# A change to a kernel

A Trainium2 kernel in raw Bass. Each change is traced through the code before it is run; then its result is given, and at the end why.

## The inputs

From the reference program:

~~~python
D_MODEL = 1024
BATCH = 1
SEQ = 256
DEPTH = 2
GRID_W = 64
CTX_LEN = 256
N_DIFF_HEADS = 6
DIFF_HEAD_DIM = 64
DIFF_V_DIM = 2 * DIFF_HEAD_DIM
N_FOURIER_GROUPS = 4
FOURIER_GROUP_DIM = 64
ATTN_QK_W = N_DIFF_HEADS * 2 * DIFF_HEAD_DIM
ATTN_V_W = N_DIFF_HEADS * DIFF_V_DIM
FOURIER_W = N_FOURIER_GROUPS * FOURIER_GROUP_DIM
EVEN_IN_W = 2 * ATTN_QK_W + ATTN_V_W + FOURIER_W
EVEN_MIX_W = ATTN_V_W + FOURIER_W
CONV_K = 3
N_EXPERTS = 16
EC_CAPACITY_FACTOR = 2
D_EXPERT = 1024
ROPE_BASE = 10000.0
Q_BLOCK = 128
EPS = 1e-6
N_EVEN = (DEPTH + 1) // 2
N_ODD = DEPTH // 2
DEPTH_2 = 1
N_MEM = 256
MIX_WIDTH = D_MODEL
M_HEADS = 4
M_WIDTH = MIX_WIDTH // 2
M_DV = M_WIDTH // M_HEADS
M_DK = M_DV // 2
CONV_K_2 = 4
CHUNK = 64
F_BIAS_LO = 3.0
F_BIAS_HI = 6.0
A_HEADS = 4
A_DV = 128
A_WIDTH = A_HEADS * A_DV
Q_LORA = 256
KV_LORA = 128
NOPE_DIM = 128
ROPE_DIM = 64
A_QK = NOPE_DIM + ROPE_DIM
ROPE_THETA = 10000.0
IN_COLS = sum(IN_SPLITS)
X_HEADS = 4
X_HD = 128
def setup_inputs(seed=0):
    out = dict(first_inputs(seed))
    for name, value in second_inputs(seed + 1).items():
        if name != "x":
            out[name + "_2"] = value
    return out
def setup_inputs(seed=0):
    import zlib
    import numpy as np
    out = dict(_drawn_inputs(seed))
    spreads = {}
    factors = {'norm_mix': 3.496,
     'norm_ffn': 4.217,
     'attn_q_norm': 8.0,
     'attn_k_norm': 8.0,
     'lam_k1': 4.058,
     'lam_q2': 4.459,
     'lam_k2': 6.682,
     'attn_subln': 5.81,
     'norm_mix_g_2': 2.934,
     'conv_b_2': 5.713,
     'b_igate_2': 197.112,
     'm_out_g_2': 29.011,
     'cq_norm_g_2': 7.738,
     'ckv_norm_g_2': 4.293,
     'qk_norm_q_2': 6.693,
     'qk_norm_k_2': 7.789,
     'a_out_g_2': 18.761,
     'norm_x_g_2': 8.0,
     'norm_mem_g_2': 8.0,
     'xq_norm_g_2': 8.0,
     'xk_norm_g_2': 8.0,
     'norm_ffn_g_2': 13.04}
    for name, (base, spread) in spreads.items():
        noise = np.random.default_rng([zlib.crc32(name.encode()), seed]).standard_normal(out[name].shape)
        drawn = base * np.exp(spread * noise) if base else spread * noise
        out[name] = __import__('jax').numpy.asarray(drawn.astype(out[name].dtype))
    for name, factor in factors.items():
        out[name] = (out[name] * factor).astype(out[name].dtype)
    return out
~~~

## The kernel

This version passes the check below. Parts that the changes do not touch are left out, as marked.

~~~python
from contextlib import ExitStack
import numpy as np
import concourse.bass as bass
from concourse import mybir
ALU = mybir.AluOpType
ACT = mybir.ActivationFunctionType
AX = mybir.AxisListType.X
F32 = mybir.dt.float32
F32R = mybir.dt.float32r
I32 = mybir.dt.int32
P = 128
D = 1024
SEQ = 256
TT = SEQ // P
KD = D // P
EPS = 1e-6
NEXP = 16
CAP = 2 * SEQ // NEXP
UNIT = 2048
SLOTS = 12
HD = 6
# ... lines 22 to 63 left out
    step = (np.arange(0, 64, 2, dtype=np.float32) / np.float32(64)).astype(np.float32)
# ... lines 65 to 79 left out
class Signal:
    def __init__(self, sem):
        self.sem, self.given, self.taken = sem, 0, {}
    def give(self, ins):
        self.given += 1
        ins.then_inc(self.sem, 1)
        return self.given
    def take(self, eng, n=1):
        self.taken[eng.engine] = self.taken.get(eng.engine, 0) + n
        eng.wait_ge(self.sem, self.taken[eng.engine])
# ... lines 90 to 95 left out
def weight_units(w):
# ... lines 97 to 106 left out
    def ada(l, ch):
        rows(f"ada{l}.{ch}", w["ada_w"][l][:, ch * D:(ch + 1) * D], 0, 4)
# ... lines 109 to 149 left out
def build(nc, w, out):
    ctx = ExitStack()
    with ctx:
        def sb(name, shape, dt=F32):
            return ctx.enter_context(nc.sbuf_tensor(name, shape, dt))
        def sem(name):
            return ctx.enter_context(nc.semaphore(name))
# ... lines 157 to 161 left out
        xn = sb("xn", [P, TT, D])
        hT = sb("hT", [P, KD, SEQ])
# ... lines 164 to 167 left out
        ada_col = sb("ada_col", [P, 3, 4, KD])
        gain = sb("gain", [P, 2, 3, KD])
        gate = sb("gate", [P, D])
        router = sb("router", [P, 2, KD, 32])
# ... lines 172 to 178 left out
        def carve(base, kb, *shape, parts=P):
            n = int(np.prod(shape))
            at = int(kb * 256)
            v = base[0:parts, at:at + n]
            if len(shape) == 1:
                return v
            names = "abcd"[:len(shape)]
            return v.rearrange(f"p ({' '.join(names)}) -> p {' '.join(names)}",
                               **{c: s for c, s in zip(names, shape)})
        S = scratch[:, :]
        XN = xn[:, :, :].rearrange("p t d -> p (t d)")
        HT = hT[:, :, :].rearrange("p k s -> p (k s)")
# ... lines 191 to 200 left out
        ident = tab("ident")
# ... lines 202 to 225 left out
        k0T, q0T = carve(S, 32, HD, 512), carve(S, 44, HD, SEQ)
        spec, w0T = carve(S, 50, 2, 2, SEQ), carve(S, 6, 2, 4, P)
        tmp_a, tmp_b = carve(XN, 0, 768), carve(XN, 3, 768)
        probs0 = carve(XN, 0, 2, 2, 512)
# ... lines 230 to 236 stand in the diff
        comb = carve(S, 29, SEQ)
        y_s = carve(S, 30, 256)
        aff = carve(S, 35, TT, NEXP)
        affT = carve(S, 36, 2, SEQ, parts=16)
        chosen, order = carve(S, 38, SEQ, parts=16), carve(S, 39, SEQ, parts=16)
# ... lines 242 to 248 stand in the diff
        vm, og = carve(S, 9, TT, 4, 129), carve(S, 14, TT, 512)
        cq, ckv = carve(S, 18, TT, 256), carve(S, 20, TT, 128)
# ... lines 251 to 253 left out
        qmT, kmT = carve(S, 39, 4, SEQ, parts=64), carve(S, 43, 4, SEQ, parts=64)
        kaT, qaT = carve(S, 47, 4, SEQ), carve(XN, 0, 4, SEQ)
        qrT, krT = carve(GT, 0, 4, SEQ, parts=64), carve(S, 51, SEQ, parts=64)
# ... lines 257 to 264 left out
        SR = scratch_split[:, :]
        h_hi, h_lo = carve(SR, 8, KD, SEQ), carve(SR, 16, KD, SEQ)
        h1_hi, h1_lo = carve(SR, 34, KD, SEQ), carve(SR, 42, KD, SEQ)
        zg_hi, zg_lo = carve(SR, 0, KD, SEQ), carve(SR, 8, KD, SEQ)
        hid = carve(S, 0, 2, 2, SEQ)
# ... lines 270 to 276 stand in the diff
        loads = {n: sem(f"load_{n}") for n in ("table", "ident", "x", "ctx", "rows", "cond", "ada", "ada1.0", "ada1.1", "ada1.2", "small", "mem", "qk_maps")}
        stored = sem("stored")
        v_step, s_step, p_step = Signal(sem("v_step")), Signal(sem("s_step")), Signal(sem("p_step"))
        signals = {}
        def sig(name):
            if name not in signals:
                signals[name] = Signal(sem(name))
            return signals[name]
        place, turns, nxt, ada_open = {}, [0] * 8, [0], [True]
        def tile(pe, name, bank=None):
            if bank is None:
                if nxt[0] % 8 == 7 and ada_open[0]:
                    nxt[0] += 1
                bank = nxt[0] % 8
                nxt[0] += 1
            if turns[bank]:
                pe.wait_ge(free[bank], turns[bank])
            turns[bank] += 1
            assert name not in place, name
            place[name] = (bank, turns[bank])
            return banks[bank]
        def done(name, ins):
            ins.then_inc(full[place[name][0]], 1)
        def product(eng, name):
            b, n = place[name]
            eng.wait_ge(full[b], n)
            return banks[b]
        def copied(eng, name):
            b, n = place[name]
            eng.wait_ge(free[b], n)
        def empty(eng, name, ins):
            b, n = place[name]
            ins.then_inc(free[b], 1)
            eng.wait_ge(free[b], n)
# ... lines 311 to 338 left out
        mem_raw, mem_n, memT = carve(spare[0], 0, TT, D), carve(spare[1], 0, TT, D), carve(spare[2], 0, KD, SEQ)
# ... lines 340 to 343 left out
                   for p, at in enumerate((TAIL, 0))]
        unit_parts_read = ({}, {})
# ... lines 346 to 352 stand in the diff
        def slot(pe, key, *shape):
            q, filled, _ = seating(seat[key])
# ... lines 355 to 358 left out
        def unit_done(key, ins):
            reads[0] += 1
            ins.then_inc(unit_read, 1)
            release[seat[key]] = (unit_read, reads[0])
        def unit_done_with(key, name):
            b, n = place[name]
# ... lines 365 to 371 stand in the diff
        act_turned, actT_ready = sem("act_turned"), sem("actT_ready")
        y_ready, combined = sem("y_ready"), sem("combined")
        def pair_cols(k):
            return slice(256 * (k // 2) + k % 2, 256 * (k // 2) + 256, 2)
        def pe_turn_rows(pe, name, src, n=KD, paired=False):
            for b in range(n // 2):
                T = tile(pe, f"{name}.{b}")
                for i in range(4):
                    k, t = 2 * b + i // 2, i % 2
# ... lines 381 to 390 stand in the diff
                        copied(pe, f"{need}.{(k - ks[0]) // 2}")
                    mm = nc.tensor.matmul(T[:, t * 256:t * 256 + width], lhs[:, k, t * P:(t + 1) * P],
                                          W[:, k, :], start=(k == ks[0]), stop=(k == ks[-1]))
            done(name, mm)
            if last:
                unit_done_with(key, name)
        def pe_turned(pe, key, name, rhs, kk, need=None):
# ... lines 398 to 467 left out
        def pe_split_unit(pe, p, n):
            sig("w_split").take(pe)
            release[seat[SPLIT_ORDER[p][n]]] = (sig("w_split").sem, sig("w_split").taken[pe.engine])
            return [z[n % 2].rearrange("p (k n) -> p k n", k=KD) for z in w_parts[p]]
        def pe_turned_split(pe, p, n, name, h, bank=None):
# ... lines 473 to 479 left out
                        mm = nc.tensor.matmul(T[:, m * SEQ:(m + 1) * SEQ], wt[:, k, m * P:(m + 1) * P],
                                              ht[:, k, :], start=(k + i == 0), stop=(k == KD - 1 and i == 2))
# ... lines 482 to 490 stand in the diff
                        mm = nc.tensor.matmul(T[:, t * 256:t * 256 + 256], ht[:, k, t * P:(t + 1) * P],
                                              wt[:, k, :], start=(k + i == 0), stop=(k == KD - 1 and i == 2))
# ... lines 493 to 508 stand in the diff
                mm = nc.tensor.matmul(T[:, t * NEXP:(t + 1) * NEXP], lg_parts[:, t * P:(t + 1) * P], tab("fold"),
                                      start=True, stop=True)
            done(f"lgn{l}", mm)
            sig("aff_ready").take(pe)
            T = tile(pe, f"affT{l}", bank=0)
            for t in range(TT):
                mm = nc.tensor.transpose(T[0:16, t * P:(t + 1) * P], aff[:, t, :], ident)
            done(f"affT{l}", mm)
            T = tile(pe, f"gate{l}.5", bank=2)
            done(f"gate{l}.5", nc.tensor.matmul(T[:, 0:256], tab("spread"), ada_rows[l][2][:, 1, :],
                                                start=True, stop=True))
            for b in range(4):
                tile(pe, f"moe_acc{l}.{b}", bank=4 + b)
            sig("order_ready").take(pe)
            T = tile(pe, f"ord{l}", bank=1)
            for t in range(TT):
# ... lines 525 to 530 stand in the diff
                product(pe, f"moe_acc{l}.{b}")
# ... lines 532 to 542 stand in the diff
                        if k % 2 == 0:
                            W, there_sem, count = expert_unit(l, e, 4 * m + k // 2)
# ... lines 545 to 551 stand in the diff
                            mm.then_inc(MOE_READ, 1)
                pe.wait_ge(rep_ready, e + (e0 + 1))
                for t in range(TT):
                    mm = nc.tensor.transpose(TR[:, 256 + t * P:256 + (t + 1) * P],
                                             w_rep[:, t, :, :].rearrange("p j c -> p (j c)"), ident)
                mm.then_inc(rep_turned, 1)
                pe.wait_ge(act_ready, e + (e0 + 1))
# ... lines 559 to 561 left out
                pe.wait_ge(actT_ready, e + (e0 + 1))
# ... lines 563 to 572 left out
                pe.wait_ge(comb_ready, e + (e0 + 1))
                pe.wait_ge(y_ready, e + (e0 + 1))
# ... lines 575 to 586 left out
        def pe_turn_rows_after(pe, name, src=None, paired=False):
            sig("xn_ready").take(pe)
            sig("xn2_ready").take(pe)
            pe_turn_rows(pe, name, xn if src is None else src, paired=paired)
        def load_ada_bias(eng, l, c, load):
            src = w["ada_b"][l].rearrange("(c j n) -> j c n", c=6, j=4)[:, 2 * c:2 * c + 2, :]
            for j in range(4):
                eng.dma_start(ada_rows[l][c][32 * j:32 * j + 32, :, :],
                              src[j:j + 1].to_broadcast([32, 2, 256])).then_inc(load, 16)
        @block.tensor
        def _(pe):
            pe.wait_ge(loads["ident"], 16)
            pe.wait_ge(loads["cond"], 32)
# ... lines 600 to 607 left out
            pe.wait_ge(loads["rows"], 16 * (len(ROWS) + 1))
# ... lines 609 to 638 left out
            def fourier(part):
                if part < 2:
                    copied(pe, "in0.9")
                    pe.wait_ge(loads["table"], 16)
# ... lines 643 to 703 left out
                    weigh0(i - 2)
            pe_ada_cols(pe, 1, 0)
# ... lines 706 to 721 stand in the diff
                    pe_turned_split(pe, 0, n, f"{part}.{u}", (h1_hi, h1_lo))
# ... lines 723 to 729 stand in the diff
            for u in range(2):
                pe_turned(pe, ("in2", u), f"in2.{u}", hT, KD, need="n2" if u == 0 else None)
            for u in range(2, 8):
                pe_natural(pe, ("in2", u), f"in2.{u}", hT, KD, 256 if u < 7 else 192)
# ... lines 734 to 787 left out
            pe.wait_ge(loads["qk_maps"], 32)
# ... lines 789 to 854 left out
            for u in range(4):
                pe_natural(pe, ("out2", u), f"out2.{u}", hT, KD, 256, ks=range(4, KD),
                           need="oaT" if u == 0 else None)
# ... lines 858 to 880 left out
            for n, (name, u) in enumerate(FF_ORDER):
                if name == "ff1":
                    pe_turned_split(pe, 1, n, f"ff1.{u}", (h_hi, h_lo), bank=u % 4)
                else:
                    sig("w_split").take(pe)
                    release[seat[(name, u)]] = (sig("w_split").sem, sig("w_split").taken[pe.engine])
# ... lines 887 to 901 left out
        ss = stat(12)
# ... lines 903 to 907 left out
        pieces = stat(8).rearrange("p (t n) -> p t n", t=2)
        soft = stat(4)
# ... lines 910 to 918 left out
        def modulation(l, sub):
            c = (2 * l, 1, 2 * l)[sub]
            return lambda k: (gain[:, l, sub, k:k + 1], ada_col[:, c, 2 * (sub // 2), k:k + 1])
# ... lines 922 to 924 left out
        def _(v):
            V = nc.vector
            def step(ins):
                v_step.give(ins)
                v.wait_ge(v_step.sem, v_step.given)
            def give(name, ins):
                sig(name).give(ins)
                v.wait_ge(sig(name).sem, sig(name).given)
            def bc(ap, shape):
                return ap.to_broadcast(shape)
            def rms(stats, parts, last=None):
                for a, n, width in parts:
                    ins = V.tensor_scalar(stats[:, a:a + n], stats[:, a:a + n], 1.0 / width, EPS, ALU.mult, ALU.add)
                    if (a, n, width) != parts[-1]:
                        step(ins)
                give("mean_ready", ins)
                sig("root_ready").take(v)
                tot = sum(n for _, n, _ in parts)
                ins = V.reciprocal(stats[:, 0:tot], stats[:, 0:tot])
                if last is None:
                    step(ins)
                else:
                    give(last, ins)
            def norm_rows(src, dst, stats=ss, parts=None):
                sig("squares_ready").take(v)
                if parts:
                    step(V.tensor_reduce(stats[:, 0:2], pieces[:, :, 0:parts], AX, ALU.add))
                rms(stats, [(0, 2, D)], "scale_ready")
                give("xn_ready", V.tensor_scalar(dst[:, 0, :], src[:, 0, :], stats[:, 0:1], None, ALU.mult))
            def turned(name, dst, mod, tiles, k0=0):
                for b in tiles:
                    T = product(v, f"{name}.{b}")
                    for i in range(2):
                        k = k0 + 2 * b + i
                        g, s = mod(k)
                        ins = V.tensor_scalar(dst[:, k, :], T[:, i * SEQ:(i + 1) * SEQ], g, s, ALU.mult,
                                              *(() if s is None else (ALU.add,)))
                    empty(v, f"{name}.{b}", ins)
# ... lines 963 to 986 left out
            def ada(l, c):
                T = product(v, f"ada{l}.{c}")
                row = ada_rows[l][c]
                empty(v, f"ada{l}.{c}", V.tensor_tensor(row, T[:, :].rearrange("p (a n) -> p a n", a=2), row, ALU.add))
            def ada_cols(l, n):
# ... lines 992 to 997 left out
                for c, sub in (((0, 0), (1, 1)) if n == 0 and l == 0 else ((0, 2 * n),)):
                    out_, scale = gain[:, l, sub, :], ada_col[:, 2 * l + c, 2 * n + 1, :]
                    own = vcol("norm_mix", 8 * l, 8)
                    if n == 1:
                        out_, scale = (z.rearrange("p (u a) -> p a u", a=2) for z in (out_, scale))
                        own = ffn_gain[:, :, 4 * l:4 * l + 4]
                    ins = V.scalar_tensor_tensor(out=out_, in0=scale, scalar=1.0, in1=own, op0=ALU.add, op1=ALU.mult)
# ... lines 1005 to 1010 stand in the diff
                        buf, parts = part
                        copied(v, f"{parts}.{u}")
                        buf = buf[:, :, u * 256:(u + 1) * 256]
                        if gated is None:
# ... lines 1015 to 1028 stand in the diff
                        empty(v, f"{name}.{u}", ins)
# ... lines 1030 to 1046 stand in the diff
                give("aff_ready", V.tensor_tensor(aff, lg_n, bc(soft[:, 0:2].unsqueeze(2), [P, 2, 16]), ALU.mult))
                T = product(v, f"affT{l}")
                empty(v, f"affT{l}", V.tensor_copy(affT[:, 0, :], T[0:16, 0:SEQ]))
                for r in range(CAP // 8):
# ... lines 1051 to 1057 left out
                def take(e, n):
                    rank = bc(tab("rank").unsqueeze(1), [P, n, CAP])
                    for t in range(TT):
                        ins = V.tensor_tensor(take_p[:, t, e:e + n, :],
                                              bc(order_n[:, t, e:e + n].unsqueeze(2), [P, n, CAP]), rank, ALU.is_equal)
                        if t == 0:
                            step(ins)
# ... lines 1065 to 1082 stand in the diff
                                                  bc(aff[:, t, :].unsqueeze(2), [P, NEXP, CAP]), ALU.mult)
                        step(ins)
                    if not first:
                        v.wait_ge(rep_turned, e + e0)
# ... lines 1087 to 1089 left out
                    v.wait_ge(rep_turned, e + (e0 + 1))
                    if not first:
                        v.wait_ge(combined, e * 4 + 4 * e0)
                    V.tensor_copy(comb, banks[1][:, 256:512]).then_inc(comb_ready, 1)
                    v.wait_ge(silu_ready, e + (e0 + 1))
                    v.wait_ge(MOE_READ, e * 12 + (12 * e0 + 8))
                    if not first:
                        v.wait_ge(act_turned, e + e0)
                    V.tensor_tensor(act_s, banks[0][:, 256:512], silu_s, ALU.mult).then_inc(act_ready, 1)
                    v.wait_ge(MOE_READ, e * 12 + (12 * e0 + 12))
                    V.tensor_tensor(y_s, banks[3][:, 0:256], gate[:, 0:256], ALU.mult).then_inc(y_ready, 1)
# ... lines 1101 to 1103 left out
                if l == 1:
                    v.wait_ge(loads["mem"], 16)
                    norm_rows(mem_raw, mem_n, ss_ctx)
                for b in range(4):
                    v.wait_ge(combined, 4 * (e0 + NEXP - 1) + b + 1)
                    xs_ = x[:, :, b * 256:(b + 1) * 256]
# ... lines 1110 to 1119 left out
            v.wait_ge(loads["x"], 16)
            norm_rows(x, xn)
            v.wait_ge(loads["ctx"], 16)
            norm_rows(ctx_raw, ctx_n, ss_ctx)
            v.wait_ge(loads["ada"], 192)
# ... lines 1125 to 1131 left out
            for u in range(9):
# ... lines 1133 to 1138 left out
                if u == 2:
                    v.wait_ge(loads["small"], 16 * N_SMALL)
# ... lines 1141 to 1147 left out
                if u == 2:
                    v.wait_ge(loads["table"], 16)
# ... lines 1150 to 1177 left out
            for i in range(2 * HD + 3):
                if i in (5, 10):
                    v.wait_ge(loads[f"ada1.{i // 5 - 1}"], 64)
# ... lines 1181 to 1193 left out
            for t in range(TT):
                o3 = o0[:, t, :].rearrange("p (h d) -> p h d", d=P)
                group_norm(o3, HD, P, tmp_a.rearrange("p (h d) -> p h d", d=P), ss, 0)
                rms(ss, [(0, HD, P)])
                ins = V.tensor_tensor(o3, o3, bc(ss[:, 0:HD].unsqueeze(2), [P, HD, P]), ALU.mult)
                if t == 0:
# ... lines 1200 to 1205 stand in the diff
            ada_cols(1, 1)
            rest_of_weights(0, 0)
            turned("n1", hT, modulation(1, 0), (0, 2))
            for half in (slice(0, 4), slice(4, 8)):
                copied(v, f"n1.{half.start // 2 + 1}")
                sig("h_hi").take(v)
                give("h_split", V.tensor_tensor(h1_lo[:, half, :], hT[:, half, :], h1_hi[:, half, :], ALU.subtract))
            rest_of_weights(0, 1)
            for n in range(4):
                rest_of_weights(0, n + 2)
            V.memset(cu[:, :, 0:1], 0.0)
            step(V.memset(cu[:, :, SEQ + 1:SEQ + 2], 0.0))
            for u in range(4):
                copied(v, f"conv_c.{u}")
                T = product(v, f"conv_u.{u}")[:, :].rearrange("p (t n) -> p t n", t=2)
# ... lines 1221 to 1223 left out
                for k in (2 * u, 2 * u + 1):
                    step(V.tensor_scalar(zc[:, k, :], cu[:, k, 0:SEQ], vcol("conv_w", k), None, ALU.mult))
                    for i in (1, 2):
                        step(V.scalar_tensor_tensor(out=zc[:, k, :], in0=cu[:, k, i:i + SEQ],
                                                    scalar=vcol("conv_w", 8 * i + k), in1=zc[:, k, :],
                                                    op0=ALU.mult, op1=ALU.add))
            for u in range(4):
                T = product(v, f"conv_b.{u}")[:, :].rearrange("p (t n) -> p t n", t=2)
                empty(v, f"conv_b.{u}", V.tensor_tensor(zg[:, 2 * u:2 * u + 2, :], T, zc[:, 2 * u:2 * u + 2, :], ALU.mult))
                sig("zg_hi").take(v)
                give("zg_split", V.tensor_tensor(zg_lo[:, 2 * u:2 * u + 2, :], zg[:, 2 * u:2 * u + 2, :],
                                                 zg_hi[:, 2 * u:2 * u + 2, :], ALU.subtract))
# ... lines 1236 to 1241 stand in the diff
            ang, kf = trig_t[:, 0, :, :], trig_t[:, 1, :, :]
            step(V.tensor_copy(pos_f, pos_i[:, :]))
# ... lines 1244 to 1246 left out
            step(V.tensor_scalar(kf, ang, 1.0 / (2 * PI), 12582912.0, ALU.mult, ALU.add))
            step(V.tensor_scalar(kf, kf, -12582912.0, None, ALU.add))
# ... lines 1249 to 1457 left out
            for b in range(4):
                t, n = b // 2, b % 2
                T = product(v, f"ff2.{b}")
                xs_ = x[:, t, n * 512:(n + 1) * 512]
                give("out_ready", V.tensor_tensor(xs_, xs_, T[:, :], ALU.add))
        @block.scalar
        def _(s):
            A = nc.scalar
            def step(ins):
                s_step.give(ins)
                s.wait_ge(s_step.sem, s_step.given)
            def squares(src, junk, stats=ss):
                for t in range(TT):
                    ins = A.activation(junk[:, t, :], src[:, t, :], ACT.Square, accum_out=stats[:, t:t + 1])
                sig("squares_ready").give(ins)
                scaled(src, junk, stats)
            def scaled(src, dst, stats):
                roots(stats, 2)
                sig("scale_ready").take(s)
# ... lines 1477 to 1485 stand in the diff
                        copied(s, f"{updated}.{i}")
                        copied(s, f"{updated}.{i + 1}")
                    n = D // parts
                    for t, c in ([(0, i), (1, i)] if parts == 4 else [(i % 2, i // 2)]):
# ... lines 1490 to 1495 stand in the diff
                sig("root_ready").give(A.activation(stats[:, 0:n], stats[:, 0:n], ACT.Sqrt))
            def turned(name, dst, mod, tiles, k0=0):
                for b in tiles:
                    T = product(s, f"{name}.{b}")
                    for i in range(2):
                        k = k0 + 2 * b + i
                        g, sh = mod(k)
                        src = T[:, i * SEQ:(i + 1) * SEQ]
                        if sh is None:
                            ins = A.activation(dst[:, k, :], src, ACT.Copy, scale=g)
                        else:
                            ins = A.activation(dst[:, k, :], src, ACT.Identity, bias=sh, scale=g)
                    empty(s, f"{name}.{b}", ins)
            def gate_out(l, ch):
                for n in range(2):
# ... lines 1511 to 1524 stand in the diff
                load_table(ACT.Silu)
# ... lines 1526 to 1531 stand in the diff
                    A.activation(silu_s, banks[0][:, 0:256], ACT.Silu).then_inc(silu_ready, 1)
                    s.wait_ge(act_turned, e + (e0 + 1))
                    A.copy(actT.rearrange("p b c -> p (b c)"), banks[1][:, 0:256]).then_inc(actT_ready, 1)
                expert(0)
                with s.Fori(1, NEXP) as e:
                    expert(e)
                if l == 1:
                    s.wait_ge(loads["mem"], 16)
                    s.wait_ge(MOE_READ, 12 * (2 * NEXP - 1) + 2)
# ... lines 1541 to 1547 left out
            s.dma_start(cond_rows[0:8, :], w["c"].rearrange("a (k p) -> (a k) p", p=P)).then_inc(loads["cond"], 16)
            s.dma_start(cond_rows[8:16, :], w["c_ctx"].rearrange("(k p) -> k p", p=P)).then_inc(loads["cond"], 16)
            s.dma_start(ident, w["constants"][:, 0:P]).then_inc(loads["ident"], 16)
            s.dma_start(x[:, :, :], w["x"][0].rearrange("(t p) d -> p t d", p=P)).then_inc(loads["x"], 16)
            s.dma_start(ctx_raw, w["ctx"][0].rearrange("(t p) d -> p t d", p=P)).then_inc(loads["ctx"], 16)
# ... lines 1553 to 1558 left out
            s.wait_ge(loads["x"], 16)
            squares(x, xn)
            s.wait_ge(loads["ctx"], 16)
# ... lines 1562 to 1564 left out
            s.dma_start(table[:, rest], w["constants"][:, rest]).then_inc(loads["table"], 16)
# ... lines 1566 to 1630 left out
            s.wait_ge(MOE_READ, 12 * NEXP)
# ... lines 1632 to 1763 left out
        def _(g):
            for name, a in ROW_SOURCES(w).items():
                at, n = ROWS[name]
                g.dma_start(vec_rows[at:at + n, :], a).then_inc(loads["rows"], 16)
            g.dma_start(ffn_rows, w["norm_ffn"].rearrange("l (u q) -> (l u) q", q=SEQ)).then_inc(loads["rows"], 16)
# ... lines 1769 to 1786 left out
            for dst, src in small:
                g.dma_start(dst, src, allow_slow_non_contiguous=True).then_inc(loads["small"], 16)
# ... lines 1789 to 1794 left out
            for i, name in enumerate(("wq_m_2", "wk_m_2")):
                g.dma_start(wqk_m[:, i, :, :], w[name][0].rearrange("h d e -> d h e"),
                            allow_slow_non_contiguous=True).then_inc(loads["qk_maps"], 16)
        @block.sync
        def _(sp):
# ... lines 1800 to 1805 left out
            sp.wait_ge(loads["cond"], 32)
            sp.wait_ge(loads["ident"], 16)
            for item in units:
                if item in ("moe0", "moe1"):
                    l = int(item[-1])
                    g0, e0 = seat[item], NEXP * l
                    mats = [w[n][l] for n in ("moe_w_gate", "moe_w_up", "moe_w_down")]
                    def load_expert(e, s):
                        rows = mats[s // 4][e, (s % 4) * 256:(s % 4 + 1) * 256, :] if isinstance(e, int) else \
# ... lines 1815 to 1817 left out
                    for s in range(SLOTS):
                        room(g0 + s)
# ... lines 1820 to 1826 stand in the diff
                    for s in range(4, SLOTS):
                        sp.wait_ge(MOE_READ, 12 * e0 + s - 3)
                        load_expert(1, s)
                    for s in range(SLOTS):
                        sp.wait_ge(MOE_READ, 12 * e0 + (9 + s if s < 4 else 13 + s))
                        load_expert(2, s)
                    with sp.Fori(3, NEXP) as e:
                        for s in range(SLOTS):
                            sp.wait_ge(MOE_READ, e * 12 + (12 * (e0 - 1) + s + 1))
# ... lines 1836 to 1838 left out
                    if l == 1:
                        sp.wait_ge(*release[g0 + SLOTS * (NEXP - 1)])
# ... lines 1841 to 1847 left out
                sp.dma_start(ring[:, q, 0:a * b].rearrange("p (a b) -> p a b", a=a),
                             src if len(src.shape) == 3 else src.unsqueeze(1)).then_inc(landed[q], 16)
            sp.wait_ge(sig("out_ready").sem, 4)
            sp.dma_start(out[0].rearrange("(t p) d -> p t d", p=P), x[:, :, :]).then_inc(stored, 16)
            sp.wait_ge(stored, 16)
def _two_pi():
    rest, parts = 2 * np.pi, []
# ... lines 1855 to 1893 left out
~~~

## The check

Each version is built for the chip and then run in the instruction-level simulator with its race detector on. The run must end, and the outputs must be finite and agree with the reference within bounds. A version can fail by a data race, a semaphore race, a deadlock, NaN or inf, wrong values, a read of memory that it has not written, or a refusal by the build. The simulator fills memory that was never written with NaN and refuses most reads of bytes that still belong to an earlier tile.

## Change 1, to the kernel above

~~~diff
--- before.py
+++ after.py
@@ -230,7 +230,7 @@
         o0 = carve(S, 0, TT, 768)
         part0 = carve(S, 32, TT, D)
         take_p, take_w = carve(S, 16, TT, NEXP, CAP), carve(S, 20, TT, NEXP, CAP)
-        xs = carve(S, 24, KD, CAP)
+        xs = carve(S, 24, 2, P)
         w_rep = carve(S, 25, TT, 4, CAP)
         silu_s, act_s = carve(S, 26, 256), carve(S, 27, 256)
         actT = carve(S, 28, 2, P)
@@ -242,7 +242,12 @@
         order_n = carve(S, 40, TT, NEXP)
         lg_n = carve(S, 40.5, TT, NEXP)
         lg_parts = carve(S, 41, SEQ)
-        extra = [carve(S, 42, UNIT), carve(S, 8, UNIT), carve(S, 0, UNIT), carve(HT, 0, UNIT)]
+        low, mid, high, turned_tile = carve(S, 0, UNIT), carve(S, 8, UNIT), carve(S, 42, UNIT), carve(HT, 0, UNIT)
+        extra = [[high, low, turned_tile, mid], [high, mid, low, turned_tile]]
+        xT = [carve(S, 8, KD, SEQ), hT]
+        rbias = carve(S, 16.5, NEXP)
+        xg_s = carve(S, 31, 256)
+        take_one = carve(S, 32, TT, CAP)
         cgT, cu = carve(S, 0, KD, SEQ), carve(S, 8, KD, SEQ + 2)
         zc, zg = carve(S, 17, KD, SEQ), carve(S, 25, KD, SEQ)
         u_pad, ucT = carve(S, 0, 4, SEQ + 3), carve(S, 5, 4, SEQ)
@@ -270,7 +275,7 @@
         hid_hi, hid_lo = carve(SR, 24, 2, 2, SEQ), carve(SR, 28, 2, 2, SEQ)
         banks = [ctx.enter_context(nc.psum_tensor(f"bank{b}", [P, 512], F32)) for b in range(8)]
         landed = [sem(f"landed{s}") for s in range(SLOTS)]
-        extra_landed = [sem(f"extra_landed{i}") for i in range(len(extra))]
+        extra_landed = [sem(f"extra_landed{i}") for i in range(4)]
         unit_read = sem("unit_read")
         full = [sem(f"full{b}") for b in range(8)]
         free = [sem(f"free{b}") for b in range(8)]
@@ -346,7 +351,7 @@
         release = {}
         def expert_unit(l, e, s):
             if isinstance(e, int) and e == 1 and s < 4:
-                return extra[s], extra_landed[s], 16 * (l + 1)
+                return extra[l][s], extra_landed[s], 16 * (l + 1)
             i = s if isinstance(e, int) and e == 0 else (s + TAIL) % SLOTS
             q, filled = seats[seat[f"moe{l}"] + i][:2]
             return ring[:, q, :], landed[q], e * 16 + 16 * (filled - (1 if i >= TAIL and not isinstance(e, int) else 0))
@@ -365,7 +370,8 @@
             release[seat[key]] = (full[b], n)
         block = ctx.enter_context(nc.Block())
         MOE_READ = sem("moe_read")
-        gathered, xs_scaled = sem("gathered"), sem("xs_scaled")
+        gathered, rows_copied, rows_turned = sem("gathered"), sem("rows_copied"), sem("rows_turned")
+        xs_scaled, picked = sem("xs_scaled"), sem("picked")
         xs_ready, rep_ready = sem("xs_ready"), sem("rep_ready")
         rep_turned, comb_ready = sem("rep_turned"), sem("comb_ready")
         silu_ready, act_ready = sem("silu_ready"), sem("act_ready")
@@ -381,10 +387,10 @@
                     cols = pair_cols(k) if paired else slice(k * P, (k + 1) * P)
                     mm = nc.tensor.transpose(T[:, i * P:(i + 1) * P], src[:, t, cols], ident)
                 done(f"{name}.{b}", mm)
-        def pe_natural(pe, key, name, lhs, kk, width, last=True, ks=None, need=None):
+        def pe_natural(pe, key, name, lhs, kk, width, last=True, ks=None, need=None, bank=None):
             ks = ks or range(kk)
             W = slot(pe, key, kk, width)
-            T = tile(pe, name)
+            T = tile(pe, name, bank=bank)
             for t in range(TT):
                 for k in ks:
                     if need and t == 0 and k % 2 == 0:
@@ -482,9 +488,9 @@
             done(name, mm)
             b, c = place[name]
             unit_parts_read[p][n] = (full[b], c)
-        def pe_natural_split(pe, p, n, name, h):
+        def pe_natural_split(pe, p, n, name, h, bank=None):
             hi, lo = pe_split_unit(pe, p, n)
-            T = tile(pe, name)
+            T = tile(pe, name, bank=bank)
             for t in range(TT):
                 for k in range(KD):
                     for i, (ht, wt) in enumerate(((h[0], hi), (h[0], lo), (h[1], hi))):
@@ -493,16 +499,31 @@
             done(name, mm)
             b, c = place[name]
             unit_parts_read[p][n] = (full[b], c)
+        def pe_router_bias(pe, l):
+            copied(pe, f"adaT{l}.1")
+            T = tile(pe, f"rb{l}")
+            for k in range(KD):
+                mm = nc.tensor.matmul(T[:, 0:NEXP], ada_col[:, 2 * l, 2, k:k + 1].to_broadcast([P, P]),
+                                      router[:, l, k, 0:NEXP], start=(k == 0), stop=(k == KD - 1))
+            done(f"rb{l}", mm)
+        def pe_router_turn(pe, l, u):
+            sig("x_ready").take(pe)
+            T = tile(pe, f"xT{l}.{u}", bank=4 + u % 2)
+            for i in range(4):
+                mm = nc.tensor.transpose(T[:, i * P:(i + 1) * P], x[:, i % 2, pair_cols(2 * u + i // 2)], ident)
+            done(f"xT{l}.{u}", mm)
+        def pe_router_logits(pe, l, u):
+            if u == 0:
+                tile(pe, f"lgp{l}", bank=0)
+                sig("router_scaled").take(pe)
+            copied(pe, f"xT{l}.{u}")
+            for k in (2 * u, 2 * u + 1):
+                j = k % 4
+                mm = nc.tensor.matmul(banks[0][32 * j:32 * j + 32, 0:SEQ], router[:, l, k, :], xT[l][:, k, :],
+                                      start=(k < 4), stop=(k >= 4))
+            if u == 3:
+                done(f"lgp{l}", mm)
         def pe_moe(pe, l):
-            pe_turn_rows_after(pe, f"nf{l}", paired=True)
-            T = tile(pe, f"lgp{l}", bank=0)
-            for k in range(KD):
-                if k % 2 == 0:
-                    copied(pe, f"nf{l}.{k // 2}")
-                j = k % 4
-                mm = nc.tensor.matmul(T[32 * j:32 * j + 32, 0:SEQ], router[:, l, k, :], hT[:, k, :],
-                                      start=(k < 4), stop=(k >= 4))
-            done(f"lgp{l}", mm)
             copied(pe, f"lgp{l}")
             T = tile(pe, f"lgn{l}", bank=1)
             for t in range(TT):
@@ -525,6 +546,8 @@
                 mm = nc.tensor.transpose(T[:, t * 16:t * 16 + 16], order[:, t * P:(t + 1) * P], ident[0:16, 0:16])
             done(f"ord{l}", mm)
             sig("take_ready").take(pe)
+            sig("xn_ready").take(pe)
+            sig("xn2_ready").take(pe)
             for b in range(4):
                 if turns[b]:
                     pe.wait_ge(free[b], turns[b])
@@ -532,11 +555,18 @@
             e0 = NEXP * l
             GU, TR, Y = banks[0], banks[1], banks[3]
             def expert(e):
-                for k in range(KD):
-                    for t in range(TT):
-                        mm = nc.tensor.matmul(banks[2][:, k * CAP:(k + 1) * CAP], xn[:, t, pair_cols(k)],
-                                              take_p[:, t, e, :], start=(t == 0), stop=(t == 1))
+                if not isinstance(e, int):
+                    pe.wait_ge(picked, e + (NEXP - 1) * l)
+                for t in range(TT):
+                    own = take_p[:, t, e, :] if isinstance(e, int) else take_one[:, t, :]
+                    for g in range(4):
+                        mm = nc.tensor.matmul(banks[2][32 * g:32 * g + 32, 0:256], own,
+                                              xn[:, t, g * 256:(g + 1) * 256], start=(t == 0), stop=(t == 1))
                 mm.then_inc(gathered, 1)
+                pe.wait_ge(rows_copied, e + (e0 + 1))
+                for b in range(2):
+                    mm = nc.tensor.transpose(banks[2][:, 256 + b * P:256 + (b + 1) * P], xg_s[:, b::2], ident)
+                mm.then_inc(rows_turned, 1)
                 pe.wait_ge(xs_ready, e + (e0 + 1))
                 for m in range(2):
                     for k in range(KD):
@@ -545,7 +575,7 @@
                             pe.wait_ge(there_sem, count)
                         for j in range(4):
                             mm = nc.tensor.matmul(
-                                GU[32 * j:32 * j + 32, m * 256:(m + 1) * 256], xs[:, k, :],
+                                GU[32 * j:32 * j + 32, m * 256:(m + 1) * 256], xs[:, k % 2, 16 * k - k % 2 * 16:16 * k - k % 2 * 16 + 32],
                                 W[:, (k % 2) * D + j * 256:(k % 2) * D + (j + 1) * 256],
                                 start=(k == 0), stop=(k == KD - 1))
                         if k % 2:
@@ -706,16 +736,26 @@
             copied(pe, "fourier")
             for u in range(4):
                 pe_natural(pe, ("out0", u), f"out0f.{u}", hT, KD, 256, last=False, ks=range(HD, KD))
+            pe_router_bias(pe, 0)
             sig("o0_ready").take(pe)
             pe_turn_rows(pe, "o0T", o0, HD)
             for u in range(4):
-                pe_natural(pe, ("out0", u), f"out0.{u}", hT, KD, 256, ks=range(HD), need="o0T" if u == 0 else None)
+                pe_natural(pe, ("out0", u), f"out0.{u}", hT, KD, 256, ks=range(HD), need="o0T" if u == 0 else None,
+                           bank=2 + u % 2)
+                if u >= 1:
+                    pe_router_turn(pe, 0, u - 1)
+                if u >= 2:
+                    pe_router_logits(pe, 0, u - 2)
             for u in range(4):
                 pe_ada(pe, 1, 5, u)
             ada_open[0] = False
+            pe_router_logits(pe, 0, 2)
+            pe_router_turn(pe, 0, 3)
+            pe_router_logits(pe, 0, 3)
             pe_moe(pe, 0)
             pe_gate(pe, 1, 2)
             pe_ada_cols(pe, 1, 1)
+            pe_router_bias(pe, 1)
             pe_turn_rows_after(pe, "n1")
             for n, (part, u) in enumerate(CONV_ORDER):
                 if part != "out1":
@@ -723,7 +763,14 @@
                 else:
                     if u == 0:
                         sig("zg_split").take(pe, 4)
-                    pe_natural_split(pe, 0, n, f"out1.{u}", (zg_hi, zg_lo))
+                    pe_natural_split(pe, 0, n, f"out1.{u}", (zg_hi, zg_lo), bank=2 + u % 2)
+                    if u >= 1:
+                        pe_router_turn(pe, 1, u - 1)
+                    if u >= 2:
+                        pe_router_logits(pe, 1, u - 2)
+            pe_router_logits(pe, 1, 2)
+            pe_router_turn(pe, 1, 3)
+            pe_router_logits(pe, 1, 3)
             pe_moe(pe, 1)
             pe_turn_rows_after(pe, "nm", mem_n)
             pe_turn_rows_after(pe, "n2")
@@ -1005,6 +1052,18 @@
                 give("gain_ready", ins)
             def residual(name, n, gated, last, part=None, between=None):
                 tmp = carve(S, 40, TT, 256)
+                if gated is not None:
+                    for c in gated:
+                        copied(v, c)
+                if gated is not None and part is not None:
+                    for u in range(n):
+                        copied(v, f"{part[1]}.{u}")
+                        buf, xs_ = (z[:, :, u * 256:(u + 1) * 256] for z in (part[0], x))
+                        gt = gate[:, u * 256:(u + 1) * 256].unsqueeze(1)
+                        step(V.tensor_tensor(buf, buf, bc(gt, [P, 2, 256]), ALU.mult))
+                        ins = V.tensor_tensor(xs_, xs_, buf, ALU.add)
+                    step(ins)
+                    part = None
                 for u in range(n):
                     xs_ = x[:, :, u * 256:(u + 1) * 256]
                     if part is not None:
@@ -1015,14 +1074,8 @@
                             step(V.tensor_tensor(xs_, xs_, buf, ALU.add))
                     T = product(v, f"{name}.{u}")[:, :].rearrange("p (t n) -> p t n", t=2)
                     if gated is not None:
-                        for c in gated:
-                            copied(v, c)
                         gt = gate[:, u * 256:(u + 1) * 256].unsqueeze(1)
-                        if part is not None:
-                            empty(v, f"{name}.{u}", V.tensor_tensor(buf, T, buf, ALU.add))
-                            step(V.tensor_tensor(tmp, buf, bc(gt, [P, 2, 256]), ALU.mult))
-                        else:
-                            empty(v, f"{name}.{u}", V.tensor_tensor(tmp, T, bc(gt, [P, 2, 256]), ALU.mult))
+                        empty(v, f"{name}.{u}", V.tensor_tensor(tmp, T, bc(gt, [P, 2, 256]), ALU.mult))
                         give(last, V.tensor_tensor(xs_, xs_, tmp, ALU.add))
                     else:
                         ins = V.tensor_tensor(xs_, xs_, T, ALU.add)
@@ -1030,17 +1083,27 @@
                         give(last, V.tensor_copy(st[:, 255:256], ident[:, 0:1]))
                         if between is not None and u == 1:
                             between()
+            def scaled_router(l):
+                T = product(v, f"rb{l}")
+                empty(v, f"rb{l}", V.tensor_copy(rbias, T[:, 0:NEXP]))
+                give("router_scaled", V.tensor_tensor(router[:, l, :, :], router[:, l, :, :],
+                                                      bc(gain[:, l, 2, :].unsqueeze(2), [P, KD, 32]), ALU.mult))
             def moe(l):
-                norm_rows(x, xn, ss, 4)
-                if l == 0:
-                    v.wait_ge(loads["ada1.2"], 64)
-                    ada(1, 2)
-                turned(f"nf{l}", hT, modulation(l, 2), (0, 2))
+                T = product(v, f"xT{l}.3")
+                empty(v, f"xT{l}.3", V.tensor_copy(xT[l][:, 6:8, :].rearrange("p k s -> p (k s)"), T[:, :]))
+                sig("squares_ready").take(v)
+                step(V.tensor_reduce(ss[:, 0:2], pieces[:, :, 0:4], AX, ALU.add))
+                rms(ss, [(0, 2, D)], "scale_ready")
                 T = product(v, f"lgp{l}")
                 empty(v, f"lgp{l}", V.tensor_copy(lg_parts, T[:, 0:SEQ]))
+                give("xn_ready", V.tensor_scalar(xn[:, 0, :], x[:, 0, :], ss[:, 0:1], None, ALU.mult))
                 T = product(v, f"lgn{l}")[:, 0:32].rearrange("p (t e) -> p t e", t=2)
-                step(V.tensor_reduce(soft[:, 0:2], T, AX, ALU.max))
-                empty(v, f"lgn{l}", V.tensor_tensor(lg_n, T, bc(soft[:, 0:2].unsqueeze(2), [P, 2, 16]), ALU.subtract))
+                for t in range(TT):
+                    ins = V.scalar_tensor_tensor(out=lg_n[:, t, :], in0=T[:, t, :], scalar=ss[:, t:t + 1], in1=rbias,
+                                                 op0=ALU.mult, op1=ALU.add)
+                empty(v, f"lgn{l}", ins)
+                step(V.tensor_reduce(soft[:, 0:2], lg_n, AX, ALU.max))
+                give("router_in", V.tensor_tensor(lg_n, lg_n, bc(soft[:, 0:2].unsqueeze(2), [P, 2, 16]), ALU.subtract))
                 sig("router_exp").take(v)
                 step(V.tensor_reduce(soft[:, 2:4], lg_n, AX, ALU.add))
                 step(V.reciprocal(soft[:, 0:2], soft[:, 2:4]))
@@ -1065,18 +1128,30 @@
                     return ins
                 give("take_ready", take(0, 2))
                 step(take(2, NEXP - 2))
+                if l == 0:
+                    v.wait_ge(loads["ada1.2"], 64)
+                    ada(1, 2)
                 copied(v, f"gate{l}.5")
                 e0 = NEXP * l
                 def expert(e):
                     first = isinstance(e, int) and l == 0
+                    if not isinstance(e, int):
+                        v.wait_ge(gathered, e + e0)
+                        V.tensor_copy(take_one, take_p[:, :, e, :]).then_inc(picked, 1)
                     if not first:
                         v.wait_ge(MOE_READ, e * 12 + 12 * e0)
-                    v.wait_ge(gathered, e + (e0 + 1))
-                    V.tensor_tensor(xs, banks[2][:, 0:256].rearrange("p (k c) -> p k c", k=KD),
-                                    bc(gain[:, l, 2, :].unsqueeze(2), [P, KD, CAP]), ALU.mult).then_inc(xs_scaled, 1)
+                    v.wait_ge(rows_turned, e + (e0 + 1))
+                    T = banks[2][:, 256:512]
+                    for b in range(2):
+                        own = xs[:, b, :].rearrange("p (g c) -> p g c", g=4)
+                        ins = V.tensor_tensor(own, T[:, b * P:(b + 1) * P].rearrange("p (g c) -> p g c", g=4),
+                                              bc(gain[:, l, 2, b::2].unsqueeze(2), [P, 4, CAP]), ALU.mult)
+                    ins.then_inc(xs_scaled, 1)
                     v.wait_ge(xs_scaled, e + (e0 + 1))
-                    V.tensor_tensor(xs, xs, bc(ada_col[:, 2 * l, 2, :].unsqueeze(2), [P, KD, CAP]),
-                                    ALU.add).then_inc(xs_ready, 1)
+                    for b in range(2):
+                        own = xs[:, b, :].rearrange("p (g c) -> p g c", g=4)
+                        ins = V.tensor_tensor(own, own, bc(ada_col[:, 2 * l, 2, b::2].unsqueeze(2), [P, 4, CAP]), ALU.add)
+                    ins.then_inc(xs_ready, 1)
                     if isinstance(e, int):
                         for t in range(TT):
                             ins = V.tensor_tensor(take_w[:, t, :, :], take_p[:, t, :, :],
@@ -1200,6 +1275,7 @@
                     step(ins)
             give("o0_ready", ins)
             turned("o0T", hT, lambda k: (subln, None), (0, 2))
+            scaled_router(0)
             residual("out0", 4, ["gate0.2.0", "gate0.2.1"], "x_ready", (part0, "out0f"))
             moe(0)
             norm_rows(x, xn, ss, 2)
@@ -1236,6 +1312,7 @@
                 rest_of_weights(0, u + 10)
             for n in (12, 13):
                 rest_of_weights(0, n + 2)
+            scaled_router(1)
             residual("out1", 4, ["gate1.2.0", "gate1.2.1"], "x_ready")
             moe(1)
             norm_rows(x, xn, ss, 2)
@@ -1477,9 +1554,13 @@
                 sig("xn2_ready").give(A.activation(dst[:, 1, :], src[:, 1, :], ACT.Copy, scale=stats[:, 1:2]))
             def load_table(func):
                 A.activation(st[:, 250:251], ident[:, 0:1], func)
-            def squares_of_x(parts, updated=None):
+            def squares_of_x(parts, updated=None, turns=None):
                 load_table(ACT.Sqrt)
                 for i in range(4):
+                    if turns is not None and i >= 2:
+                        T = product(s, f"xT{turns}.{i - 2}")
+                        empty(s, f"xT{turns}.{i - 2}", A.copy(
+                            xT[turns][:, 2 * i - 4:2 * i - 2, :].rearrange("p k s -> p (k s)"), T[:, :]))
                     if not updated:
                         sig("x_ready").take(s)
                     elif i % 2 == 0:
@@ -1490,6 +1571,9 @@
                         ins = A.activation(xn[:, t, c * n:(c + 1) * n], x[:, t, c * n:(c + 1) * n], ACT.Square,
                                            accum_out=pieces[:, t, c:c + 1])
                 sig("squares_ready").give(ins)
+                if turns is not None:
+                    T = product(s, f"xT{turns}.2")
+                    empty(s, f"xT{turns}.2", A.copy(xT[turns][:, 4:6, :].rearrange("p k s -> p (k s)"), T[:, :]))
                 scaled(x, xn, ss)
             def roots(stats, n):
                 sig("mean_ready").take(s)
@@ -1511,14 +1595,13 @@
                     T = product(s, f"gate{l}.{ch}.{n}")
                     empty(s, f"gate{l}.{ch}.{n}", A.copy(gate[:, n * 512:(n + 1) * 512], T[:, :]))
             def moe(l):
-                squares_of_x(4)
+                squares_of_x(4, turns=l)
                 load_table(ACT.Exp)
-                turned(f"nf{l}", hT, modulation(l, 2), (1, 3))
                 for b in range(4):
                     bank, n = place[f"moe_acc{l}.{b}"]
                     s.wait_ge(free[bank], n - 1)
                     A.activation(banks[bank][:, :], table[:, 0:512], ACT.Copy, scale=0.0).then_inc(full[bank], 1)
-                copied(s, f"lgn{l}")
+                sig("router_in").take(s)
                 sig("router_exp").give(A.activation(lg_n, lg_n, ACT.Exp))
                 T = product(s, f"gate{l}.5")
                 empty(s, f"gate{l}.5", A.copy(gate[:, 0:256], T[:, 0:256]))
@@ -1526,6 +1609,8 @@
                 e0 = NEXP * l
                 def expert(e):
                     first = isinstance(e, int) and l == 0
+                    s.wait_ge(gathered, e + (e0 + 1))
+                    A.copy(xg_s, banks[2][:, 0:256]).then_inc(rows_copied, 1)
                     s.wait_ge(MOE_READ, e * 12 + (12 * e0 + 8))
                     if not first:
                         s.wait_ge(act_ready, e + e0)
@@ -1820,7 +1905,7 @@
                         if l == 1 and s >= TAIL:
                             sp.wait_ge(*unit_parts_read[0][len(CONV_ORDER) - 1])
                         load_expert(0, s)
-                    left = (("ao11", "ao11", "o0T.2", "lgp0"), ("conv_b.3", "out1.3", "out1.3", "lgp1"))[l]
+                    left = (("ao11", "o0T.2", "out0.3", "lgp0"), ("conv_b.3", "out1.3", "out1.3", "lgp1"))[l]
                     for s in range(4):
                         product(sp, left[s])
                         load_expert(1, s)
~~~

### Trace

1. Hunks in order.
- `xs` becomes `[P, 2, 128]` at S 24 KiB, still 1 KiB.
- `extra` becomes a list per layer. New are `xT` (S 8-16, or hT), `rbias` S 16.5, `xg_s` S 31-32 and `take_one` S 32-32.25. `extra_landed` stays at four, and `expert_unit` indexes `extra[l][s]`.
- Semaphores `rows_copied`, `rows_turned` and `picked` are new.
- `pe_natural` and `pe_natural_split` gain `bank`. `pe_router_bias`, `pe_router_turn` (banks 4 and 5) and `pe_router_logits` (bank 0) are new. `pe_moe` loses its row turning and logits.
- PE takes `xn_ready` and `xn2_ready` after `take_ready`.
- The gather becomes row-wise in bank 2 columns 0:256, with transposes into columns 256:512. Gate/up operands slice the new `xs`.
- PE's block interleaves out0/out1 (banks 2, 3) with turns and logits.
- Vector: `residual` adds the gated part first; `scaled_router` is new; `moe` loses norm and turning, and `ada(1, 2)` moves from its head to after `take(2, NEXP - 2)`.
- Scalar: `squares_of_x` copies xT tiles; `moe` takes `router_in`; each expert copies `xg_s`.
- Sync: the layer-0 `left` tuple changes.

2. Does the new `xs` keep its meaning? Row 32g+c of `xg_s` holds xn columns 256g to 256g+255 of chosen token c. `xg_s[:, b::2]` transposed puts column 256g+2p+b on partition p, at free place 32g+c of half b. `pair_cols(k)` is 256*(k//2)+k%2+2p, so k=2g+b. The slice start is 16k-16(k%2): 0 for k=0, 0 for k=1, 32 for k=3, 96 for k=7. These match, and so does `gain[:, l, 2, b::2]`.

3. Are the bank 2 accumulations safe? For t=0 four matmuls with start hit quadrants 0 to 3, then t=1 adds. The Trainium skill's PSUM page clears the bits per bank and quadrant, so interleaved quadrants do not clear one another. Scalar reads 0:256 after `gathered`. PE transposes only after `rows_copied`, and Vector reads after `rows_turned`. PE's next gather follows `xs_ready`, which follows Vector's read of the bank. No two engines meet there.

4. `take_one`: for e=1, `v.wait_ge(gathered, e + e0)` is 1 in layer 0, so expert 0's gather is over before the copy. PE waits `picked >= 2` at e=2. In layer 1 with e=2, PE waits 2+15=17, after 15 picks in layer 0. For e=15 the counts are 15 and 30. The counts agree.

5. Scratch overlaps. xT[0] occupies 8-16. w0T (6-10) is older than ao11 on PE, and the passing load of this region was gated on ao11. Expert 1 now loads low after o0T.2 (o0 is 0-6), hT after out0.3 (last PE reader of hT) and mid after lgp0 (last reader of xT[0]). Layer 1 loads hT after lgp1. `rbias` lies inside take_p (16-20) but is read for `lg_n` before take_p is written on the same engine. In layer 1 it lies between cu's end (16.06) and zc's start (17). `xg_s` is clear of y_s (30-31), and `take_one` of aff (35). The destination expression in `load_expert` is left out.

6. Does the interleaving of layer 0 stall? PE issues out0.0 and out0.1, then turn 0 needs x_ready 1, which Vector gives from out0.0. Then come out0.2, turn 1 (x_ready 2) and logits 0, which need xT0.0 copied. Scalar copies it at i=2, before its third x_ready take. Then come out0.3, turn 2 (x_ready 3) and logits 1; Scalar's i=3 copies xT0.1 once x_ready 3 is given. xT0.2 is copied after four x_ready, all reachable. xT0.3 takes bank 5 after xT0.1 is freed, and Vector's `moe` copies it first. lgp0 completes. No stall here. `router_scaled` is given before `residual`, from rb0, which PE produced earlier.

7. The moved `ada(1, 2)`. Which waits went with its old place? `ada` ends with `empty(v, f"ada{l}.{c}", ...)`, the increment that frees the bank of tile ada1.2. Which bank is it? `pe_ada` is left out, but `if nxt[0] % 8 == 7 and ada_open[0]: nxt[0] += 1` withholds bank 7 from the rotation, and `ada_open[0] = False` stands directly after `pe_ada(pe, 1, 5, u)`, the last ada product. So the ada tiles occupy bank 7, ada1.2 being the last before the MoE.

8. Who needs bank 7 next? In `pe_moe`, `tile(pe, f"moe_acc{l}.{b}", bank=4 + b)` with b=3 takes bank 7, and `tile` does `pe.wait_ge(free[bank], turns[bank])`. Taking the six ada tiles of two layers as turns 1 to 6, moe_acc0.3 is turn 7 and waits free[7] >= 6, the sixth being ada1.2. Scalar's `moe` does likewise: `s.wait_ge(free[bank], n - 1)` with n=7.

9. Does Vector reach ada1.2 without those engines? Scalar's order is: squares, the four moe_acc zeroings (blocked at b=3), `sig("router_in").take(s)`, then `sig("router_exp").give(...)`. Vector's order is: lg_n, `give("router_in", ...)`, `sig("router_exp").take(v)`, softmax, affT, the choosing rounds, `take_ready`, `take(2, NEXP - 2)`, then `ada(1, 2)`. So Vector waits for router_exp, Scalar gives it only after free[7], and free[7] comes only from Vector's later `ada(1, 2)`. The cycle closes.

10. Could something open it? Scalar's wait precedes the give on the same queue, and the Trainium skill describes the Scalar queue as strict FIFO. Vector's ada also sits behind its own wait. PE makes a second cycle: it blocks at moe_acc0.3 before `ord{l}`, the transposed order the takes depend on. Previously `ada(1, 2)` ran before the lgp0 copy, so free[7] had risen in time. In layer 1 no ada tile remains pending.

11. Remaining place: `residual` adds part0*gate to x before out0, and the loop then adds out0*gate. The sum is unchanged, and `step(ins)` orders it. The router folding gives ss*(x·(gain*router)) + shift·router, equal to the old logits. The bias matmul reads the router before `scaled_router` rewrites it, ordered through rb0.

12. Weighing: data layout, scratch and new semaphores close. The one fault is the moved `ada(1, 2)`, which stops Scalar and Vector in layer 0's MoE on every schedule. It rests on bank 7 being ada1.2's bank, which the reservation line shows though `pe_ada` itself is left out. The forecast is a hang.

Verdict before the run: it deadlocks (chance of passing: 10 in 100).

### Result

The version deadlocked.

~~~text
DeadlockException: Deadlock detected!
simulate(): machine quiescent with 16 timeline(s) still parked — deadlock:
  core 0 I-1291: parked on SemWait { wait: SyncWait { sync_type: semaphore, id: 173, ant_name: Some("aff_ready"), wait_mode: sem_ge_imm, wait_value: Some(1), wait_reg: None }, receive_overhead_ns: 12 }
  core 0 I-5769: parked on SemWait { wait: SyncWait { sync_type: semaphore, id: 201, ant_name: Some("router_exp"), wait_mode: sem_ge_imm, wait_value: Some(1), wait_reg: None }, receive_overhead_ns: 7 }
  core 0 I-7563: parked on SemWait { wait: SyncWait { sync_type: semaphore, id: 132, ant_name: Some("free7"), wait_mode: sem_ge_imm, wait_value: Some(6), wait_reg: None }, receive_overhead_ns: 8 }
[cut]
~~~

## Trying a fix

Step 9 found it: Scalar waits free7 >= 6, Vector router_exp >= 1; the aff_ready wait is PE's, and the message is cut. Late release recurs: rb1 keeps a rotating bank until `scaled_router(1)`, while PE's eighth later tile, a convolution product, needs that bank.

~~~diff
--- before.py
+++ after.py
@@ -1105,4 +1105,7 @@
                 step(V.tensor_reduce(soft[:, 0:2], lg_n, AX, ALU.max))
                 give("router_in", V.tensor_tensor(lg_n, lg_n, bc(soft[:, 0:2].unsqueeze(2), [P, 2, 16]), ALU.subtract))
+                if l == 0:
+                    v.wait_ge(loads["ada1.2"], 64)
+                    ada(1, 2)
                 sig("router_exp").take(v)
                 step(V.tensor_reduce(soft[:, 2:4], lg_n, AX, ALU.add))
@@ -1129,7 +1132,4 @@
                 give("take_ready", take(0, 2))
                 step(take(2, NEXP - 2))
-                if l == 0:
-                    v.wait_ge(loads["ada1.2"], 64)
-                    ada(1, 2)
                 copied(v, f"gate{l}.5")
                 e0 = NEXP * l
@@ -1281,4 +1281,5 @@
             norm_rows(x, xn, ss, 2)
             ada_cols(1, 1)
+            scaled_router(1)
             rest_of_weights(0, 0)
             turned("n1", hT, modulation(1, 0), (0, 2))
@@ -1313,5 +1314,4 @@
             for n in (12, 13):
                 rest_of_weights(0, n + 2)
-            scaled_router(1)
             residual("out1", 4, ["gate1.2.0", "gate1.2.1"], "x_ready")
             moe(1)
~~~

Vector now frees bank 7 before it waits for router_exp, so Scalar can zero it and give the exponential. rb1 is freed before the convolution rotation returns to its bank, and its gain is ready after `ada_cols(1, 1)`. Counts stay as they were. `rbias` at 16.5 KiB now lives through the convolution, between cu and zc; a left-out view there, or another fault hidden by the hang, is the remaining risk. Chance of passing: 77 in 100.

The patched version passed the check.

The run confirms that the hang is gone (nothing ran on a chip); it proves neither of the two moves alone. The patch cures by freeing each bank in time, with no added wait. It gives up the late place of `ada(1, 2)`, which now stands before the softmax and the choosing, and `rbias` is held longer. "PE's eighth later tile" rests on the left-out `tile` line of `pe_turned_split`, so the second hang is likely, not shown.

## Why change 1 failed

The rule comes from the code's waits: the call that frees a bank must not stand behind a signal that another engine gives only after waiting for that bank. In the passing kernel Scalar also zeroed the accumulators before the exp, but `ada(1, 2)` ran before the `lgp0` copy, ahead of Vector's wait for the exp.

The `rb1` tile falls likely under the same rule, since its release stood behind the convolution products. The kernel before the change had no such tile. A chip would hang too: the Trainium skill's page on hangs names an unsatisfiable set of semaphore waits as a cause.

The trace in hindsight. The trace's forecast was right. Step 9 decided it, with the bank and the count that steps 7 and 8 drew although `pe_ada` is left out.

Step 10 is false: "it blocks at moe_acc0.3 before `ord{l}`". PE is parked earlier, at `aff_ready`, which stands before the `moe_acc` loop.

Step 12 is likely false: "The one fault is the moved `ada(1, 2)`". Layer 1 was not weighed for the bank that `rb1` holds. Four `n1` tiles and four convolution tiles bring the rotation back to it, if the left-out line of `pe_turned_split` rotates, while `scaled_router(1)` stood after all the convolution work. In the patched version it stands directly after `ada_cols(1, 1)`. No run had the first repair without the second, so this fault was not seen by itself.

To carry over. When a call that frees a PSUM bank is moved later on one engine, check every engine that waits for that bank's next turn, and whether the moved call now stands behind something that engine gives only after the wait. Count also how many rotating tiles follow a held one before its bank comes round.
